# A change to a kernel

A Trainium2 kernel in raw Bass. Each change is traced through the code before it is run; then its result is given, and at the end why.

## The inputs

From the reference program:

~~~python
D_MODEL = 1024
BATCH = 1
SEQ = 512
DEPTH = 2
N_MEM = 256
BLOCK_Q = 128
MIX_WIDTH = D_MODEL
MEM_WIDTH = D_MODEL // 4
MAIN_WIDTH = MIX_WIDTH - MEM_WIDTH
MEM_HEADS = 4
MEM_DIM = MEM_WIDTH // MEM_HEADS
MLA_V = 64
MLA_HEADS = MAIN_WIDTH // MLA_V
MLA_NOPE = 64
MLA_ROPE = 32
MLA_QK = MLA_NOPE + MLA_ROPE
Q_LORA = 384
KV_LORA = 256
ROPE_THETA = 10000.0
MAX_POS_OFFSET = 4096
FOX_DIM = 64
FOX_HEADS = MAIN_WIDTH // FOX_DIM
EPS = 1e-6
N_A = (DEPTH + 1) // 2
N_B = DEPTH // 2
A_IN = Q_LORA + KV_LORA + MLA_ROPE + MEM_WIDTH + MIX_WIDTH
B_IN = 3 * MAIN_WIDTH + FOX_HEADS + MEM_WIDTH + MIX_WIDTH
CHUNK = 64
HGRN_BLOCK = 16
SB_BLOCK = 128
N_EVEN = (DEPTH + 1) // 2
N_ODD = DEPTH // 2
A_HEADS = 4
A_DK = 128
A_DV = 128
A_QK = A_HEADS * A_DK
A_V = A_HEADS * A_DV
B_HEADS = 4
B_HD = 128
B_WIDTH = B_HEADS * B_HD
P_EVEN = 2 * A_QK + 2 * A_V + 3 * B_WIDTH
MIX_EVEN = A_V + B_WIDTH
C_HEADS = 8
C_DQK = 64
C_DV = 128
C_QK = C_HEADS * C_DQK
C_V = C_HEADS * C_DV
def setup_inputs(seed=0):
    out = dict(first_inputs(seed))
    for name, value in second_inputs(seed + 1).items():
        if name != "x":
            out[name + "_2"] = value
    return out
def setup_inputs(seed=0):
    import zlib
    import numpy as np
    out = dict(_drawn_inputs(seed))
    spreads = {}
    factors = {'norm_pre': 2.839,
     'norm_post': 4.898,
     'mem_norm': 8.0,
     'q_norm_a': 6.825,
     'kv_norm_a': 4.431,
     'ada_b_2': 2.892,
     'norm_mix_g_2': 8.0,
     'norm_ffn_g_2': 8.0,
     'hgrn_norm_g_2': 8.0,
     'odd_conv_b_2': 64.0,
     'odd_norm_g_2': 64.0,
     'ffn_conv_b_2': 21.402,
     'final_g_2': 8.195,
     'odd_conv_w_2': 5.505}
    for name, (base, spread) in spreads.items():
        noise = np.random.default_rng([zlib.crc32(name.encode()), seed]).standard_normal(out[name].shape)
        drawn = base * np.exp(spread * noise) if base else spread * noise
        out[name] = jnp.asarray(drawn.astype(out[name].dtype))
    for name, factor in factors.items():
        out[name] = (out[name] * factor).astype(out[name].dtype)
    return out
~~~

## The kernel

This version passes the check below. Parts that the changes do not touch are left out, as marked.

~~~python
from contextlib import ExitStack
import numpy as np
import concourse.bass as bass
from concourse import mybir
P = 128
S = 512
NB = S // P
D = 1024
KT = D // P
M = 256
DEPTH = 2
EPS = 1e-6
# ... lines 13 to 16 left out
HD = 64
# ... lines 18 to 23 left out
GROUP = 32
RING = 3
SPLIT = 2
BY_GROUP = 5
CHUNK = 256
PIECES = 8
OUT_BY_ACT = ((0, 1, 2, 3), (0, 2))
ROT = 6
# ... lines 32 to 46 left out
VEC_ROWS = {}
for _tile, _names in enumerate([
# ... lines 49 to 55 left out
    for _n, _k in _names:
        VEC_ROWS[_n] = (_tile, _at, _k)
        _at += _k
# ... lines 59 to 65 stand in the diff
    _at += _k
C_ID, C_ONE, C_NINCL, C_NONE, C_CAUSAL, C_ROT, C_FREQ = 0, 128, 256, 384, 512, 640, 768
C_COLS = 769
HG_LEVELS = [1, 2, 4, 8, 16, 32, 64]
# ... lines 70 to 77 left out
    half = ROPE // 2
# ... lines 79 to 89 left out
    before = np.where(t <= s, -1e30, 0.0).astype(np.float32)
    return np.concatenate([c, m.reshape(P, -1), before], axis=1)
def weight_plan(a):
    def k8(name, w, lo, hi):
        v = w.rearrange("(t p) n -> p t n", p=P)
        return [(name, v[:, :, c:min(c + CHUNK, hi)], KT, min(CHUNK, hi - c)) for c in range(lo, hi, CHUNK)]
    plan = []
    ada = [("ada", c[1], KT, CHUNK) for l in range(DEPTH) for c in k8("ada", a["ada_w_2"][l], 0, 6 * D)]
    def add(chunks, behind=()):
        for n, c in enumerate(chunks):
# ... lines 100 to 112 stand in the diff
         ("q_nope", q[:, :, 6:HEADS, 0:NOPE], 3, (HEADS - 6) * NOPE)])
    kv = a["w_kv_up_a"][0].rearrange("(t p) (h n) -> p t h n", p=P, n=NOPE + HD)
    add([("kv_up", kv[:, :, :, 0:NOPE], 2, MAIN), ("kv_up", kv[:, :, :, NOPE:NOPE + HD], 2, MAIN)])
    add(k8("out_a", a["w_out"][0], 0, D), (0, 1, 1, 1))
    w = a["w_in_b"][0]
    gates = k8("in_b.gate", w, 2572, 3596)
# ... lines 119 to 123 left out
    for name, lo, behind in (("qa", 0, (0, 1)), ("fa", 512, (1, 1)), ("ia", 1024, (1, 1)), ("qb", 2048, ()), ("kb", 2560, ()),
                          ("vb", 3072, ()), ("ga", 1536, (1, 1))):
# ... lines 126 to 130 left out
        for lo, hi in FFN_PARTS:
# ... lines 132 to 148 left out
TURNED = 3
# ... lines 150 to 164 left out
        self.eng, self.seen = eng, {}
    def wait_ge(self, sem, value):
        if self.seen.get(sem.name, 0) < value:
            self.eng.wait_ge(sem, value)
            self.seen[sem.name] = value
class Chain:
    def __init__(self, eng, sem):
        self.eng, self.sem, self.n = eng, sem, 0
# ... lines 173 to 180 left out
def two_block_kernel(nc, a, out):
    plan = weight_plan(a)
    landing = []
    for n, (_, src, kt, _) in enumerate(plan):
        landing.append((landing[n - RING] if n >= RING else 0) + 16 * (kt if len(src.shape) == 4 else 1))
    with ExitStack() as ctx:
        def sb(name, shape, dt=F32):
            return ctx.enter_context(nc.sbuf_tensor(name, shape, dt))
        def sem(name):
            return ctx.enter_context(nc.semaphore(name))
        banks = [ctx.enter_context(nc.psum_tensor(f"bank{n}", [P, S], F32)) for n in range(8)]
        ssq_bank, mod_bank = banks[ROT], banks[ROT + 1]
        x = sb("x", [P, KT, S])
        ring = sb("ring", [P, RING, KT * CHUNK])
# ... lines 195 to 199 left out
        vecs = sb("vecs", [P, VEC_TILES * P])
# ... lines 201 to 204 left out
        sq = sb("sq", [P, 2, S])
# ... lines 206 to 216 left out
        wh = sb("wh", [P, SPLIT, KT * CHUNK], F32R)
        wl = sb("wl", [P, SPLIT, KT * CHUNK], F32R)
        slab = sb("slab", [P, 120 * 256])
        base = nc.sbuf_base - 120 * 1024
        def at(name, kb, *shape, dt=F32):
            return nc.alloc_sbuf_tensor_at(name, [P, *shape], dt, offset=base + int(kb * 1024))
        def pair(name, kh, kl, *shape):
            return at(name + "h", kh, *shape, dt=F32R), at(name + "l", kl, *shape, dt=F32R)
        ident = consts[:, C_ID:C_ID + P]
# ... lines 226 to 231 left out
        turned_sums = consts[:, C_CAUSAL:C_CAUSAL + 2 * SUMS]
        freq = consts[:, C_FREQ:C_FREQ + 1]
# ... lines 234 to 246 stand in the diff
        cqs, ckvs, kr = pair("cqs", 80, 86, 3, S), pair("ckvs", 92, 96, 2, S), at("kr", 100, S)
        rt, qr = at("rt", 48, 4, S), at("qr", 106, HEADS * ROPE // P, S)
# ... lines 249 to 251 left out
        qm = at("qm", 76, 2, S)
# ... lines 253 to 261 left out
        qb, kb, vb = (at(n, 48 + 8 * i, 4, S) for i, n in enumerate(("qb", "kb", "vb")))
# ... lines 263 to 290 left out
        maxima = nc.dram_tensor("maxima", (ML_HEADS, S), F32, kind="Internal").ap()
        out_n, out_tok = at("out_n", 0, KT, S), at("out_tok", 16, NB, D)
# ... lines 293 to 299 stand in the diff
        filled = sem("banks_filled")
        emptied = {"act": sem("emptied_by_act"), "dve": sem("emptied_by_dve"),
                   "scores": sem("scores_emptied_by_act")}
        sq_ready, sq_used, sq_added = sem("square_ready"), sem("square_summed"), sem("square_pair_added")
        ssq_taken, var_ready, rstd_ready = sem("ssq_taken"), sem("inverse_ready"), sem("rstd_ready")
        wh_ready, wl_ready, w_part = sem("weights_high_part"), sem("weights_low_part"), sem("chunk_part_used")
        wh_half, halved = sem("weights_high_first_half"), []
        xh_ready, xl_ready, scaled = sem("high_part"), sem("low_part"), sem("normed")
        x_added = sem("x_tile_added")
        ada_done, ada_summed, ada_kept = sem("ada_partial"), sem("ada_summed"), sem("ada_pair_kept")
# ... lines 310 to 331 left out
        first_spread = sem("first_gate_maxima_spread")
        qk_conv, qk_silu, qk_pads, pads = sem("qk_conv"), sem("qk_ready"), sem("qk_pads"), sem("conv_pads")
# ... lines 334 to 340 stand in the diff
        released, tile_chunk, mark = [], [], {}
        def wait_emptied(eng, key):
            _, owner, nth, _ = tiles[index[key]]
            eng.wait_ge(emptied[owner], nth + 1)
        def load_vectors(eng, queue):
            for name, (tile, row, k) in list(VEC_ROWS.items())[queue::3]:
                base, _, l = name.partition("/")
# ... lines 348 to 351 left out
                eng.dma_start(vec_tok[row:row + k, tile, :], src.rearrange("(r p) -> r p", p=P)).then_inc(
# ... lines 353 to 355 left out
        def _(eng):
            pe = Engine(eng)
            owned = {"act": 0, "dve": 0, "scores": 0}
            counts = {"spread": 0, "sq": 0, "sq_sum": 0, "ada": 0, "sum": 0, "hn": 0, "part": 0}
            def free(n):
                _, who, nth, _ = tiles[n]
                if who in emptied:
                    pe.wait_ge(emptied[who], nth + 1)
                else:
                    pe.wait_ge(*who)
            def bank(key, owner):
                if len(rotation) >= ROT:
                    free(rotation[-ROT])
                rotation.append(len(tiles))
                return opened(key, owner, banks[(len(rotation) - 1) % ROT])
# ... lines 371 to 377 left out
            def warm(count, aside=False, n=S):
                if not count:
                    return
                if aside:
                    pe.wait_ge(ssq_taken, counts["hn"])
                elif len(rotation) >= ROT:
                    free(rotation[-ROT])
                b = ssq_bank if aside else banks[len(rotation) % ROT]
                for _ in range(count):
                    eng.matmul(b[:, 0:n], ident, consts[:, 0:n], start=True, stop=True)
# ... lines 388 to 400 left out
            def done(ins):
                ins.then_inc(filled, 1)
            def chunk(stage):
                n = len(chunks)
                name, _, kt, cols = plan[n]
                assert name == stage, (name, stage)
                chunks.append("pe")
                while len(chunks) < len(plan) and plan[len(chunks)][0] == "ada":
                    chunks.append("ada")
                    counts["ada"] += 1
                m = len(released)
                released.append(None)
                pe.wait_ge(wl_ready, m + 1)
                return m, [v[:, m % SPLIT, 0:kt * cols].rearrange("p (t n) -> p t n", t=kt) for v in (wh, wl)]
            def chunk_done(m, part=None):
                released[m] = (filled, len(tiles)) if part is None else (w_part, part)
            def ada_sums(lag):
                while counts["sum"] + 2 <= counts["ada"] - lag:
                    j = counts["sum"]
                    pe.wait_ge(ada_done, j + 2)
                    if j:
                        pe.wait_ge(ada_kept, j // 2)
                    for n in range(2):
                        src = acc[:, (j + n) % ACC, :].rearrange("p (h g c) -> p g h c", h=2, g=NB)
                        for g in range(NB):
                            mm = eng.matmul(mod_bank[g * GROUP:(g + 1) * GROUP, SUMS * n:SUMS * (n + 1)], ones[:, 0:GROUP],
                                            src[:, g], start=True, stop=True, skip_group_check=True)
                    mm.then_inc(ada_summed, 2)
                    counts["sum"] += 2
            def three(o, ws, cols, xs, k, toks, first, last, swap=False):
                for i, (a_, b_) in enumerate(((0, 0), (0, 1), (1, 0))):
                    w, xx = ws[a_][:, k, cols], xs[b_][:, k, toks]
                    l_, r_ = (xx, w) if swap else (w, xx)
                    mm = eng.matmul(o, l_, r_, start=(first and i == 0), stop=(last and i == 2))
                return mm
            def features(key, owner, ws, cols, xs, kts, ready, n=S):
                b = bank(key, owner)
                for k in range(kts):
                    pe.wait_ge(xl_ready, SPLIT_AT[ready] + k + 1)
                    mm = three(b[0:cols.stop - cols.start, 0:n], ws, cols, xs, k, slice(0, n), k == 0, k == kts - 1)
                done(mm)
            def tokens(key, owner, ws, cols, xs, kts, blk, ready):
                b = bank(key, owner)
                pe.wait_ge(xl_ready, SPLIT_AT[ready] + kts)
                for k in range(kts):
                    mm = three(b[:, 0:cols.stop - cols.start], ws, cols, xs, k, slice(blk * P, (blk + 1) * P),
                               k == 0, k == kts - 1, swap=True)
                done(mm)
            def group_sums(src, groups, first, last):
                for g in groups:
                    mm = eng.matmul(ssq_bank[g * GROUP:(g + 1) * GROUP, 0:P], ones[:, 0:GROUP], src[:, g * P:(g + 1) * P],
                                    start=first, stop=last, skip_group_check=True)
                return mm
            def norm_spread(last_use, groups=NB):
# ... lines 455 to 457 left out
                rows = groups * GROUP
# ... lines 459 to 472 left out
            def ssq(t, total):
                i = counts["sq"]
                pe.wait_ge(sq_ready, i + 1)
                if t == 0:
                    pe.wait_ge(ssq_taken, counts["hn"])
                    counts["hn"] += 1
                group_sums(sq[:, i % 2, :], range(NB), t == 0, t == total - 1).then_inc(sq_used, 1)
                counts["sq"] += 1
            def ssq_summed():
# ... lines 482 to 485 left out
                pe.wait_ge(sq_added, counts["sq_sum"])
                group_sums(sq_sum, range(NB), True, False).then_inc(sq_used, 1)
                for t in (KT - 2, KT - 1):
                    ssq(t, KT)
            def wide(keys, owner, ws, xs, kts, ready, n=S, behind=None):
                bs = [bank(key, owner) for key in keys]
                for k in range(kts):
                    pe.wait_ge(xl_ready, SPLIT_AT[ready] + k + 1)
                    for t, b in enumerate(bs):
                        mm = three(b[:, 0:n], ws, slice(t * P, (t + 1) * P), xs, k, slice(0, n), k == 0, k == kts - 1)
                        if k == kts - 1:
                            done(mm)
                    if behind is not None:
                        behind(k)
            def project(stage, nchunks, owner, ready, xs, tok=False, lag=None, fill=0, t=0):
                warm(fill)
                for _ in range(nchunks):
                    m, ws = chunk(stage)
                    cols = ws[0].shape[2]
# ... lines 505 to 508 left out
                    elif cols == CHUNK:
                        wide([(stage, t), (stage, t + 1)], owner, ws, xs, KT, ready)
                        t += 2
                    else:
                        features((stage, t), owner, ws, slice(0, cols), xs, KT, ready)
                    chunk_done(m)
# ... lines 515 to 535 stand in the diff
                for n in range(VEC_TILES):
# ... lines 537 to 608 stand in the diff
            norm_spread((cq_normed, 5))
            ada_sums(1)
            b = bank(("krot",), "dve")
            wait_emptied(pe, ("kr",))
            done(eng.matmul(b[ropes, :], rot, kr[ropes, :], start=True, stop=True))
            project("in_a.gate", 4, "act", "x_a", xa, lag=1)
# ... lines 615 to 638 left out
            def last_values():
                value_tiles(v_tiles[5:])
                chunk_done(m)
            value_tiles(v_tiles[:5])
            mark["att0"] = len(released)
            def attention(l, projected_last):
# ... lines 645 to 651 stand in the diff
                            kd, n, at_col = (NOPE + ROPE, HD + 2)[l], keys(h, i), column(h, i)
                            first, last = i == blocks[0], i == blocks[-1]
# ... lines 654 to 656 left out
                            else:
                                g_ = h - HEADS
                                rows = slice(HD * (g_ % 2), HD * (g_ % 2) + HD)
# ... lines 660 to 954 left out
            def out_second(stage, parts, xs, ready, last, between=None):
                for c in range(4):
# ... lines 957 to 960 left out
                    else:
                        bs = [bank(stage + (2 * c + t,), "dve") for t in range(2)]
# ... lines 963 to 1026 left out
            def ml_weights(pair):
                for j in range(3):
                    bs = [bank(("qk", 2 * pair + n, j), "dve") for n in range(2)]
                    for i in range(j, NB):
                        nb, c0 = TRI_BANK[i]
                        if nb == j:
                            for n, b in enumerate(bs):
                                rows = slice(64 * n, 64 * n + 64)
# ... lines 1035 to 1101 left out
            for half in range(2):
                for j in range(NB):
                    b = bank(("out", j, half), "act" if j in OUT_BY_ACT[half] else "dve")
                    pe.wait_ge(out_normed, KT // 2 * (half + 1))
                    for k in range(4):
# ... lines 1107 to 1112 stand in the diff
            return columns.rearrange("p (j r) -> p j r", r=GROUP)[:, :, 0:heads]
        def take(eng, key, owner):
            n = index[key]
            assert tiles[n][1] == owner
            eng.wait_ge(filled, n + 1)
            return tiles[n][3]
        def peek(eng, key):
            n = index[key]
            eng.wait_ge(filled, n + 1)
            return tiles[n][3]
        def transposed(eng, who, l, h, owner):
            for g in (0, 1) if owner == "act" else (2,):
# ... lines 1125 to 1127 left out
                for i in BLOCKS[g]:
# ... lines 1129 to 1131 left out
                    rows = probsT[:, h % TURNED, (i - skip) * P:(i - skip) * P + nk * turned(h)]
                    dst = rows.rearrange("p (j n) -> p j n", j=nk)[:, :, skip * P:(skip + 1) * P]
                    ins = eng.activation(dst, src, ACT.Copy) if owner == "act" else eng.tensor_copy(dst, src)
                ins.then_inc(emptied[owner], 1)
        @block.sync
# ... lines 1137 to 1150 stand in the diff
                        eng.dma_start(dst[:, t, :].rearrange("p (h n) -> p h n", h=src.shape[2]), src[:, t]
                                      ).then_inc(landed[n % RING], 16)
                    continue
                eng.dma_start(dst, src).then_inc(landed[n % RING], 16)
            for half in range(2):
                for j in range(NB):
                    wait_emptied(sp, ("out", j, half))
                    cols = slice(half * S, (half + 1) * S)
                    eng.dma_start(out[0, j * P:(j + 1) * P, cols], out_tok[:, j, cols]).then_inc(stored, 16)
            eng.wait_ge(stored, 16 * 2 * NB)
        @block.scalar
        def _(eng):
            act = Engine(eng)
# ... lines 1164 to 1170 stand in the diff
            eng.dma_start(pos_i[:, :], a["positions"][0].partition_broadcast(P)).then_inc(loaded_p, 16)
            def split_weights(upto):
# ... lines 1173 to 1179 stand in the diff
                    eng.activation(wh[:, m % SPLIT, h:w], ring[:, n % RING, h:w], ACT.Copy).then_inc(wh_ready, 1)
                    used["w"] += 1
            def split_half(m):
                n = pe_at[m]
                act.wait_ge(*released[m - SPLIT])
                act.wait_ge(landed[n % RING], landing[n])
                h = plan[n][2] * plan[n][3] // 2
                eng.activation(wh[:, m % SPLIT, 0:h], ring[:, n % RING, 0:h], ACT.Copy).then_inc(wh_half, 1)
                halved.append(m)
            def empty(key, out, func=ACT.Copy, part=None, owner="act", **kw):
                split_weights(tile_chunk[index[key]] + 2)
                b = take(act, key, owner)
                eng.activation(out, b[:, :] if part is None else b[part], func, **kw).then_inc(emptied[owner], 1)
            def high(src, dst, sem_in=None, value=0):
                if sem_in is not None:
                    act.wait_ge(sem_in, value)
                eng.activation(dst, src, ACT.Copy).then_inc(xh_ready, 1)
            def high_normed(tmp, dst, ts=range(KT)):
                for t in ts:
                    used["n"] += 1
                    high(tmp[:, t % 2, :], dst[0][:, t, :], scaled, used["n"])
            def square(src, t=None):
# ... lines 1202 to 1204 left out
                eng.activation(sq[:, i % 2, :], src, ACT.Square).then_inc(sq_ready, 1)
# ... lines 1206 to 1212 left out
            def root(rows=P):
                k = used["norm"]
                act.wait_ge(var_ready, k + 1)
                v = var[0:rows, k % 2, :] if k == BY_GROUP else roots[0:rows, k % 2, :]
                eng.activation(v, v, ACT.Sqrt).then_inc(rstd_ready, 1)
                used["norm"] += 1
            def load_roots():
                chain.link(eng.activation(early[:, :], ones[:, 0:1], ACT.Sqrt))
            def load_exponentials():
# ... lines 1222 to 1259 stand in the diff
            for t in range(5):
# ... lines 1261 to 1281 stand in the diff
            for t in range(3):
                high(cq[:, t, :], cqs[0][:, t, :], cq_normed, t + 1)
            for t in range(2):
                high(ckv[:, t, :], ckvs[0][:, t, :], cq_normed, 3 + t + 1)
            eng.activation(cs[:, :], vecs[:, 0:KT], ACT.Silu).then_inc(cs_ready, 1)
# ... lines 1287 to 1291 left out
            for name, dst in (("q", qf), ("k", kf)):
                for h in range(0, HEADS, 2):
# ... lines 1294 to 1296 left out
                    eng.activation(dst[0:NOPE, h + 1, :], b[NOPE:P, :], ACT.Copy).then_inc(emptied["act"], 1)
# ... lines 1298 to 1383 left out
            half_bank = (slice(0, P), slice(0, CHUNK))
# ... lines 1385 to 1608 left out
        def _(eng):
# ... lines 1610 to 1621 left out
            def ada_steps(count):
                for _ in range(count):
# ... lines 1624 to 1631 left out
                    for k in range(1, KT):
                        ins = eng.scalar_tensor_tensor(out=s, in0=w[:, k, :], scalar=cs[:, k:k + 1], in1=s,
# ... lines 1634 to 1639 left out
            def add_squares(pair):
                i = used["squares"]
                dve.wait_ge(sq_ready, i + 2)
                if pair == 0:
                    ins = eng.tensor_tensor(sq_sum[:, :], sq[:, i % 2, :], sq[:, (i + 1) % 2, :], ALU.add)
                else:
                    dve.wait_ge(sq_added, used["pairs"])
                    chain.link(eng.tensor_tensor(sq_sum[:, :], sq_sum[:, :], sq[:, i % 2, :], ALU.add))
                    ins = eng.tensor_tensor(sq_sum[:, :], sq_sum[:, :], sq[:, (i + 1) % 2, :], ALU.add)
# ... lines 1649 to 1651 left out
            def inverse(count, width, groups=NB, squares=None):
# ... lines 1653 to 1658 left out
                rows = slice(0, groups * GROUP)
# ... lines 1660 to 1672 left out
            def root_of(k):
                return peek(dve, ("rs", k))
            def scale_by(k, src, dst, gains, ready, n=S):
                rs = root_of(k)
# ... lines 1677 to 1682 left out
            def low(src, dst, shift=None):
                used["x"] += 1
                dve.wait_ge(xh_ready, used["x"])
                hi, lo = dst
                hi = hi.bitcast(F32)
                if shift is None:
                    eng.tensor_tensor(lo, src, hi, ALU.subtract).then_inc(xl_ready, 1)
                else:
                    eng.scalar_tensor_tensor(out=lo, in0=src, scalar=shift, in1=hi, op0=ALU.add, op1=ALU.subtract
                                             ).then_inc(xl_ready, 1)
# ... lines 1693 to 1695 left out
            def normed_split(gains, tmp, dst, shifts=None, summed=False):
# ... lines 1697 to 1700 left out
                rs = root_of(used["norm"] - 1)
                def tail(t):
                    low(tmp[:, t % 2, :], (dst[0][:, t, :], dst[1][:, t, :]), None if shifts is None else shifts[t])
                for t, g in enumerate(gains):
                    if t >= 2:
                        dve.wait_ge(xl_ready, used["x"])
                    eng.scalar_tensor_tensor(out=tmp[:, t % 2, :], in0=x[:, t, :], scalar=g, in1=rs[:, :],
                                             op0=ALU.mult, op1=ALU.mult).then_inc(scaled, 1)
                    if t >= 1:
                        tail(t - 1)
                tail(KT - 1)
# ... lines 1712 to 1742 stand in the diff
            sr, cr = sin[:, :], cos[:, :]
            chain.link(eng.tensor_copy(pr, pos_i[:, :]))
# ... lines 1745 to 1747 left out
            chain.link(eng.tensor_scalar(tr, tr, magic, None, ALU.subtract))
# ... lines 1749 to 1755 left out
            chain.link(eng.tensor_scalar(cr, sr, float(np.pi / 2), None, ALU.add))
            chain.link(eng.tensor_scalar(tr, cr, float(np.pi), 2 * float(np.pi), ALU.is_gt, ALU.mult))
# ... lines 1758 to 1763 stand in the diff
            eng.tensor_copy(identb[:, :], ident).then_inc(const_ready, 1)
            eng.tensor_copy(causal[:, :], consts[:, C_CAUSAL:C_CAUSAL + P]).then_inc(const_ready, 1)
            inverse(3, Q_LORA)
            inverse(2, KV_LORA)
            scale_by(2, cq, cq, [vec("q_norm_a", t) for t in range(3)], cq_normed)
            scale_by(3, ckv, ckv, [vec("kv_norm_a", t) for t in range(2)], cq_normed)
# ... lines 1770 to 1775 left out
            def turned_parts(key, src, par, rows):
                b = take(dve, key, "dve")
                dve.wait_ge(sin_ready, 2)
                eng.tensor_tensor(rt[rows, par, :], b[rows, :], sin[rows, :], ALU.mult).then_inc(emptied["dve"], 1)
                chain.link(eng.tensor_tensor(rt[rows, 2 + par, :], src, cos[rows, :], ALU.mult))
                wait_emptied(dve, key)
            dve.wait_ge(xl_ready, used["x"])
            turned_parts(("krot",), kr[ropes, :], 1, ropes)
            eng.tensor_tensor(kr[ropes, :], rt[ropes, 1, :], rt[ropes, 3, :], ALU.add).then_inc(kr_ready, 1)
# ... lines 1785 to 1842 left out
            def out_first(l):
# ... lines 1844 to 1848 left out
                rs = root_of(used["norm"] - 1)
# ... lines 1850 to 1855 left out
                        eng.scalar_tensor_tensor(out=xb[1][:, t - 2, :], in0=x[:, t - 2, :], scalar=vec("norm_pre", KT + t - 2),
                                                 in1=xb[0][:, t - 2, :].bitcast(F32), op0=ALU.mult, op1=ALU.subtract
                                                 ).then_inc(xl_ready, 1)
# ... lines 1859 to 2002 left out
            def softplus(h):
# ... lines 2004 to 2006 left out
                for j in range(3):
# ... lines 2008 to 2011 left out
                    ins = eng.scalar_tensor_tensor(out=soft[:, c], in0=b[:, 0:n], scalar=0.0, in1=lnb[:, c],
# ... lines 2013 to 2088 left out
            for t in range(KT):
# ... lines 2090 to 2093 left out
                for k in range(1, 4):
                    ins = eng.scalar_tensor_tensor(out=u, in0=qk_raw[:, t, k:k + S], scalar=wcol(k, t), in1=u,
# ... lines 2096 to 2109 left out
            for pair in range(ML_HEADS // 2):
                dve.wait_ge(dec_masked, 2 * pair + 2)
                for j in range(3):
                    for h in (2 * pair, 2 * pair + 1):
# ... lines 2114 to 2117 left out
                        eng.scalar_tensor_tensor(out=W[:, c], in0=b[:, 0:n], scalar=64.0 ** -0.5, in1=W[:, c],
                                                 op0=ALU.mult, op1=ALU.mult).then_inc(emptied["dve"], 1)
            ds, rs = den_sq, head_rs
# ... lines 2121 to 2140 left out
            normed(3, D, x, out_n, [vec("final_g_2", t) for t in range(KT)], out_normed, squares=2)
            for half in range(2):
                for j in range(NB):
                    if j not in OUT_BY_ACT[half]:
                        empty(("out", j, half), out_tok[:, j, half * S:(half + 1) * S])
        @block.gpsimd
# ... lines 2147 to 2153 stand in the diff
                    n = pe_at[m]
                    w = plan[n][2] * plan[n][3]
                    h = w // 2 if m in halved else 0
                    if h:
                        pool.wait_ge(wh_half, halved.index(m) + 1)
                        eng.tensor_tensor(wl[:, m % SPLIT, 0:h], ring[:, n % RING, 0:h],
                                          wh[:, m % SPLIT, 0:h].bitcast(F32), ALU.subtract)
                    pool.wait_ge(wh_ready, m + 1)
                    eng.tensor_tensor(wl[:, m % SPLIT, h:w], ring[:, n % RING, h:w],
                                      wh[:, m % SPLIT, h:w].bitcast(F32), ALU.subtract).then_inc(wl_ready, 1)
# ... lines 2164 to 2166 left out
            wait_emptied(pool, ("xT", KT - 1))
            eng.dma_start(masks_f[:], a["const_f32"][:, C_COLS:]).then_inc(loaded_masks, 16)
# ... lines 2169 to 2173 left out
            def low_piece(m, i):
                n = pe_at[m]
                w = plan[n][2] * plan[n][3] // PIECES
                cols = slice(i * w, (i + 1) * w)
                pool.wait_ge(wh_ready, m + 1)
                ins = eng.tensor_tensor(wl[:, m % SPLIT, cols], ring[:, n % RING, cols],
# ... lines 2180 to 2287 left out
~~~

## The check

Each version is built for the chip and then run in the instruction-level simulator with its race detector on. The run must end, and the outputs must be finite and agree with the reference within bounds. A version can fail by a data race, a semaphore race, a deadlock, NaN or inf, wrong values, a read of memory that it has not written, or a refusal by the build. The simulator fills memory that was never written with NaN and refuses most reads of bytes that still belong to an earlier tile. The race detector takes semaphore waits and drains, with what follows from them, as order. Queue order serves between TensorE's matmuls and transposes, except in the row-tile case below; on another engine it does not order a compute instruction's write after an earlier compute instruction's read, whatever the distance. It also counts as data races, when nothing orders them, two engines on one PSUM bank and 32-partition quadrant, reads included; two matmuls from different row tiles of one tiling mode into one bank and quadrant; and two Pool instructions in which different Q7 cores both read or both write the same 16 partitions, the cores being counted from each operand's start partition. A wait on an engine's compute instruction covers its earlier compute instructions. Most reads of SBUF or PSUM bytes last written under another tensor's name are refused, padding included.

## Change 1, to the kernel above

~~~diff
--- before.py
+++ after.py
@@ -59,7 +59,7 @@
 VEC_TILES = 4
 SHARED = ((), (1, 3, 5))
 SPLIT_AT, _at = {}, 0
-for _n, _k in [("mem", 8), ("x_a", 8), ("cq", 3), ("ckv", 2), ("y_a", 8), ("x_b", 8), ("y_b", 8), ("x_even", 8),
+for _n, _k in [("x_a", 8), ("mem", 8), ("cq", 3), ("ckv", 2), ("y_a", 8), ("x_b", 8), ("y_b", 8), ("x_even", 8),
                ("y_even", 8), ("x_ffn0", 8), ("ffn0/0", 12), ("ffn0/1", 10), ("x_odd", 8), ("y_odd", 8),
                ("x_ffn1", 8), ("ffn1/0", 12), ("ffn1/1", 10)]:
     SPLIT_AT[_n] = _at
@@ -100,13 +100,12 @@
             plan.append(c)
             for _ in range(behind[n] if n < len(behind) else 0):
                 plan.append(ada.pop(0))
-    for l in range(DEPTH):
-        add(k8("mem.v", a["w_mem_kv"][l], M, 2 * M))
-    for l in reversed(range(DEPTH)):
-        add(k8("mem.k", a["w_mem_kv"][l], 0, M))
     w = a["w_in_a"][0]
-    add(k8("in_a.cq", w, 0, 256) + k8("in_a.cq", w, 256, 512) + k8("in_a.kr", w, 512, 672)
-        + k8("in_a.qm", w, 672, 928))
+    add(k8("in_a.cq", w, 0, 256) + k8("in_a.cq", w, 256, 512) + k8("in_a.kr", w, 512, 672))
+    for name, lo in (("mem.v", M), ("mem.k", 0)):
+        for l in range(DEPTH):
+            add(k8(name, a["w_mem_kv"][l], lo, lo + M))
+    add(k8("in_a.qm", w, 672, 928))
     add(k8("in_a.gate", w, 928, 1952))
     q = a["w_q_up_a"][0].rearrange("(t p) (h n) -> p t h n", p=P, n=NOPE + ROPE)
     add([("q_rope", q[:, :, :, NOPE:], 3, HEADS * ROPE), ("q_nope", q[:, :, 0:6, 0:NOPE], 3, 6 * NOPE),
@@ -234,13 +233,11 @@
         sq_sum = at("sq_sum", 110, S)
         km = at("km", 112, DEPTH, 2, M)
         vm = at("vm", 116, DEPTH, 2, M)
-        x_tok, m_tok, vec_tok = at("x_tok", 32, NB, D), at("m_tok", 48, 2, D), at("vec_tok", 56, VEC_TILES, P)
-        masks_f, ktok = at("masks_f", 40, (len(HG_LEVELS) + 2) * P), at("ktok", 32, 2, S)
-        kwl, kwh = (at(n, kb, DEPTH, KT * CHUNK, dt=F32R) for n, kb in (("kwl", 48), ("kwh", 64)))
-        mem_n = at("mem_n", 64, KT, M)
-        mh, ml = pair("mem", 80, 88, KT, M)
+        x_tok, m_tok, vec_tok = at("x_tok", 32, NB, D), at("m_tok", 88, 2, D), at("vec_tok", 56, VEC_TILES, P)
+        masks_f = at("masks_f", 40, (len(HG_LEVELS) + 2) * P)
+        mem_n = at("mem_n", 80, KT, M)
+        mh, ml = pair("mem", 64, 72, KT, M)
         xa = pair("xa", 0, 16, KT, S)
-        tmp_a = at("tmp_a", 106, 2, S)
         pos_i, posf, turn = at("pos_i", 96, S, dt=I32), at("posf", 98, S), at("turn", 100, S)
         cos, sin = at("cos", 102, S), at("sin", 104, S)
         cq, ckv = at("cq", 48, 3, S), at("ckv", 54, 2, S)
@@ -293,7 +290,8 @@
         def vec(name, n=0):
             tile, row, _ = VEC_ROWS[name]
             return vecs[:, tile * P + row + n:tile * P + row + n + 1]
-        loaded_x, loaded_m, loaded_masks = sem("loaded_x"), sem("loaded_m"), sem("loaded_masks")
+        loaded_x = [sem("loaded_x_first_half"), sem("loaded_x_second_half")]
+        loaded_m, loaded_masks = sem("loaded_m"), sem("loaded_masks")
         loaded_c, loaded_p = sem("loaded_constants"), sem("loaded_positions")
         loaded_v = [sem("vectors_by_act"), sem("vectors_by_pool"), sem("vectors_by_sync")]
         landed = [sem(f"chunk_landed{n}") for n in range(RING)]
@@ -334,7 +332,6 @@
         f_scaled, silu_done, rs_kept = sem("forget_rows_biased"), sem("gate_silu"), sem("row_scales_kept")
         x_shared = sem("residual_added_by_pool")
         post_scaled, mem_normed, cq_normed = sem("post_scaled"), sem("mem_normed"), sem("cq_normed")
-        mem_high, mem_low = sem("memory_weights_high"), sem("memory_weights_low")
         conv_ready, gelu_ready = sem("conv_ready"), sem("gelu_ready")
         stored, out_normed = sem("stored"), sem("out_normed")
         tiles, index, chunks, rotation = [], {}, [], []
@@ -515,21 +512,6 @@
                     if lag is not None:
                         ada_sums(lag)
             pe.wait_ge(loaded_c, 16)
-            pe.wait_ge(loaded_m, 16)
-            def joint(name, ws, b, ks):
-                o = name[:, :].rearrange("p (l n) -> p l n", l=DEPTH)
-                for k in ks:
-                    pe.wait_ge(xl_ready, SPLIT_AT["mem"] + k + 1)
-                    mm = three(o, ws, slice(None), (mh, ml), k, slice(b * P, (b + 1) * P), k == 0, k == KT - 1, swap=True)
-                return mm
-            def both(w):
-                return w[:, :, :].rearrange("p l (t n) -> p t l n", t=KT)
-            for k in range(0, KT, 2):
-                b = bank(("mT", k), "dve")
-                for j in range(4):
-                    t = eng.transpose(b[:, j * P:(j + 1) * P],
-                                      m_tok[:, j % 2, (k + j // 2) * P:(k + j // 2 + 1) * P], ident)
-                done(t)
             def turn_vectors():
                 for queue in range(3):
                     pe.wait_ge(loaded_v[queue], 16 * len(list(VEC_ROWS)[queue::3]))
@@ -537,72 +519,69 @@
                     rows = max(r + k for t, r, k in VEC_ROWS.values() if t == n)
                     b = bank(("vec", n), "dve")
                     done(eng.transpose(b[:, 0:rows], vec_tok[0:rows, n, :], ident[0:rows, 0:rows]))
-            for k in range(4):
-                if k == 2:
-                    turn_vectors()
-                i = counts["sq"]
-                pe.wait_ge(sq_ready, i + 1)
-                group_sums(sq[:, i % 2, 0:M], range(2), k == 0, False)
-                group_sums(sq[:, i % 2, M:2 * M], range(2), False, k == 3).then_inc(sq_used, 1)
-                counts["sq"] += 1
-            counts["hn"] += 1
-            warm(2, n=S // 2)
-            norm_spread((mem_normed, KT), 2)
-            warm(7, n=S // 2)
-            for _ in range(2 * DEPTH):
-                chunks.append("mem")
-            bs = [bank(("vm", b), "act") for b in range(2)]
-            pe.wait_ge(mem_low, DEPTH)
+            def turn_memory():
+                pe.wait_ge(loaded_m, 16)
+                for k in range(0, KT, 2):
+                    b = bank(("mT", k), "dve")
+                    for j in range(4):
+                        t = eng.transpose(b[:, j * P:(j + 1) * P],
+                                          m_tok[:, j % 2, (k + j // 2) * P:(k + j // 2 + 1) * P], ident)
+                    done(t)
+            def sum_memory():
+                pe.wait_ge(ssq_taken, counts["hn"])
+                for k in range(4):
+                    i = counts["sq"]
+                    pe.wait_ge(sq_ready, i + 1)
+                    group_sums(sq[:, i % 2, 0:M], range(2), k == 0, False)
+                    group_sums(sq[:, i % 2, M:2 * M], range(2), False, k == 3).then_inc(sq_used, 1)
+                    counts["sq"] += 1
+                counts["hn"] += 1
             for k in range(KT):
-                for b in range(2):
-                    mm = joint(bs[b], (both(wh), both(wl)), b, (k,))
-                    if k == KT - 1:
-                        done(mm)
-            mark["mem.v"] = len(tiles)
-            pe.wait_ge(loaded_x, 16)
-            for k in range(KT):
+                pe.wait_ge(loaded_x[k // 4], 16)
                 b = bank(("xT", k), "dve")
                 for j in range(NB):
                     t = eng.transpose(b[:, j * P:(j + 1) * P], x_tok[:, j, k * P:(k + 1) * P], ident)
                 done(t)
+                if k == 3:
+                    turn_vectors()
                 if k >= 2:
                     ssq(k - 2, KT)
             for k in range(KT - 2, KT):
                 ssq(k, KT)
-            pe.wait_ge(mem_low, 2 * DEPTH)
-            for b in range(2):
-                done(joint(bank(("ktok", b), "act"), (both(kwh), both(kwl)), b, range(KT)))
-                if b == 0:
-                    norm_spread((scaled, KT))
-            def turn_keys():
-                for l in range(DEPTH):
-                    kb_ = bank(("kT", l), "act")
-                    for b in range(2):
-                        wait_emptied(pe, ("ktok", b))
-                    for c in range(2):
-                        for b in range(2):
-                            t = eng.transpose(kb_[:, (2 * c + b) * P:(2 * c + b + 1) * P],
-                                              ktok[:, b, (2 * l + c) * P:(2 * l + c + 1) * P], ident)
-                    done(t)
-            for c in range(2):
-                m, ws = chunk("in_a.cq")
-                wide([("cq", 2 * c + t) for t in range(2)], "act", ws, xa, KT, "x_a")
-                chunk_done(m)
-                if c == 0:
-                    turn_keys()
-                ada_sums(1)
+            warm(2, n=S // 2)
+            norm_spread((scaled, KT))
+            warm(3, n=S // 2)
+            m, ws = chunk("in_a.cq")
+            wide([("cq", t) for t in range(2)], "act", ws, xa, KT, "x_a")
+            chunk_done(m)
+            turn_memory()
+            m, ws = chunk("in_a.cq")
+            features(("cq", 2), "act", ws, slice(0, P), xa, KT, "x_a")
+            sum_memory()
+            features(("cq", 3), "act", ws, slice(P, 2 * P), xa, KT, "x_a")
+            chunk_done(m)
             m, ws = chunk("in_a.kr")
             features(("cq", 4), "act", ws, slice(0, P), xa, KT, "x_a")
-            for t in range(2):
-                ssq(t, 3)
+            norm_spread((mem_normed, KT), 2)
             features(("kr",), "act", ws, slice(P - NOPE, P + ROPE), xa, KT, "x_a")
             chunk_done(m)
-            ssq(2, 3)
-            ada_sums(1)
+            for l in range(DEPTH):
+                m, ws = chunk("mem.v")
+                for b in range(2):
+                    tokens(("vm", l, b), "act", ws, slice(0, M), (mh, ml), KT, b, "mem")
+                chunk_done(m)
+                for t in ((0, 1), (2,))[l]:
+                    ssq(t, 3)
+            for l in range(DEPTH):
+                m, ws = chunk("mem.k")
+                for t in range(2):
+                    features(("km", l, t), "act", ws, slice(t * P, (t + 1) * P), (mh, ml), KT, "mem", n=M)
+                chunk_done(m)
+                if l == 0:
+                    for t in range(2):
+                        ssq(t, 2)
             m, ws = chunk("in_a.qm")
             features(("in_a.qm", 0), "act", ws, slice(0, P), xa, KT, "x_a")
-            for t in range(2):
-                ssq(t, 2)
             norm_spread((cq_normed, 3))
             features(("in_a.qm", 1), "act", ws, slice(P, 2 * P), xa, KT, "x_a")
             chunk_done(m)
@@ -645,7 +624,7 @@
                 def scores(h):
                     if h == HEADS:
                         wait_emptied(pe, (("in_a.qm", "in_b.qm")[l], 1))
-                        wait_emptied(pe, ("kT", DEPTH - 1))
+                        wait_emptied(pe, ("km", DEPTH - 1, 1))
                     for g, blocks in enumerate(BLOCKS):
                         b = bank(("s", l, h, g), "act")
                         for i in blocks:
@@ -1107,6 +1086,8 @@
                         t = eng.transpose(b[:, k * P:(k + 1) * P], out_n[:, 4 * half + k, j * P:(j + 1) * P], ident)
                     done(t)
             assert len(chunks) == len(plan)
+        def xa_tmp(t):
+            return (mod_bank, ssq_bank)[t % 2][:, :]
         def odd_y_of(h):
             return og[:, h, :] if h < 2 else tiles[index[("yb", h)]][3][:, :]
         def heads_of(columns, heads):
@@ -1137,14 +1118,16 @@
         def _(eng):
             sp = Engine(eng)
             eng.dma_start(consts[:, :], a["const_f32"][:, 0:C_COLS]).then_inc(loaded_c, 16)
-            eng.dma_start(m_tok[:], a["mem"][0].rearrange("(b p) d -> p b d", p=P)).then_inc(loaded_m, 16)
+            for half in range(2):
+                cols = slice(half * S, (half + 1) * S)
+                eng.dma_start(x_tok[:, :, cols], a["x"][0][:, cols].rearrange("(b p) d -> p b d", p=P)).then_inc(loaded_x[half], 16)
             load_vectors(eng, 2)
             for n, (name, src, kt, cols) in enumerate(plan):
-                if n == DEPTH:
-                    eng.dma_start(x_tok[:], a["x"][0].rearrange("(b p) d -> p b d", p=P)).then_inc(loaded_x, 16)
+                if n == 2:
+                    eng.dma_start(m_tok[:], a["mem"][0].rearrange("(b p) d -> p b d", p=P)).then_inc(loaded_m, 16)
                 if n >= RING:
                     user = chunks[n - RING]
-                    sp.wait_ge({"pe": wl_ready, "ada": ada_done, "mem": mem_low}[user], chunks[:n - RING + 1].count(user))
+                    sp.wait_ge({"pe": wl_ready, "ada": ada_done}[user], chunks[:n - RING + 1].count(user))
                 dst = ring[:, n % RING, 0:kt * cols].rearrange("p (t n) -> p t n", t=kt)
                 if len(src.shape) == 4:
                     for t in range(kt):
@@ -1164,7 +1147,7 @@
             chain = Chain(eng, act_step)
             used = {"sq": 0, "norm": 0, "w": 0, "n": 0, "added": 0, "summed": 0}
             sq_free = []
-            pe_at = [n for n, c in enumerate(plan) if c[0] not in ("ada", "mem.v", "mem.k")]
+            pe_at = [n for n, c in enumerate(plan) if c[0] != "ada"]
             load_vectors(eng, 0)
             eng.dma_start(bf[0:HEADS, 0:1], a["b_f"].rearrange("a h -> h a")).then_inc(loaded_p, 16)
             eng.dma_start(bf[0:16, 1:2], a["odd_gate_b_2"].rearrange("a h -> h a")).then_inc(loaded_p, 16)
@@ -1173,7 +1156,8 @@
                 while used["w"] < min(upto, len(released)):
                     m = used["w"]
                     n = pe_at[m]
-                    act.wait_ge(*(released[m - SPLIT] if m >= SPLIT else (filled, mark["mem.v"])))
+                    if m >= SPLIT:
+                        act.wait_ge(*released[m - SPLIT])
                     act.wait_ge(landed[n % RING], landing[n])
                     w = plan[n][2] * plan[n][3]
                     h = w // 2 if m in halved else 0
@@ -1222,38 +1206,20 @@
                 chain.link(eng.activation(early[:, :], ones[:, 0:1], ACT.Exp))
             act.wait_ge(loaded_c, 16)
             load_roots()
-            def split_memory(n, dst):
-                act.wait_ge(landed[n % RING], landing[n])
-                eng.activation(dst, ring[:, n % RING, :], ACT.Copy).then_inc(mem_high, 1)
             def square_memory(k):
                 wait_emptied(act, ("mT", 2 * k))
                 square(mem_n[:, 2 * k:2 * k + 2, :])
-            def empty_memory(key, out):
-                b = take(act, key, "act")
-                eng.activation(out, b[:, :].rearrange("p (l n) -> p l n", l=DEPTH), ACT.Copy).then_inc(emptied["act"], 1)
-            for k in range(4):
-                square_memory(k)
-            split_memory(0, wh[:, 0, :])
-            root(2 * GROUP)
-            split_memory(1, wh[:, 1, :])
-            for t in range(KT):
-                high(mem_n[:, t, :], mh[:, t, :], mem_normed, t + 1)
-            split_memory(2, kwh[:, 1, :])
-            act.wait_ge(xl_ready, SPLIT_AT["mem"] + KT)
-            split_memory(3, kwh[:, 0, :])
-            for b in range(2):
-                empty_memory(("vm", b), vm[:, :, b, :])
             for k in range(KT):
                 wait_emptied(act, ("xT", k))
                 square(x[:, k, :])
                 if k == 3:
                     split_weights(1)
-            split_weights(2)
             root()
-            empty_memory(("ktok", 0), ktok[:, 0, :].rearrange("p (l n) -> p l n", l=DEPTH))
-            high_normed(tmp_a, xa, range(4))
-            empty_memory(("ktok", 1), ktok[:, 1, :].rearrange("p (l n) -> p l n", l=DEPTH))
-            high_normed(tmp_a, xa, range(4, KT))
+            for t in range(KT):
+                used["n"] += 1
+                high(xa_tmp(t), xa[0][:, t, :], scaled, used["n"])
+                if t == 1:
+                    split_weights(2)
             def square_lora(t):
                 wait_emptied(act, ("cq", t))
                 square(cq[:, t, :] if t < 3 else ckv[:, t - 3, :])
@@ -1261,21 +1227,32 @@
                 dst = cq[:, t, :] if t < 3 else ckv[:, t - 3, :]
                 empty(("cq", t), dst)
                 if t == 1:
-                    for l in range(DEPTH):
-                        empty(("kT", l), km[:, l, :, :].rearrange("p c m -> p (c m)"))
+                    for k in range(4):
+                        square_memory(k)
+                if t == 2:
+                    root(2 * GROUP)
+                if t == 3:
                     act.wait_ge(angle_ready, 1)
                     eng.activation(sin[:, :], sin[:, :], ACT.Sin).then_inc(sin_ready, 1)
                     eng.activation(cos[:, :], cos[:, :], ACT.Sin).then_inc(sin_ready, 1)
                     load_roots()
-                if t == 2:
-                    for u in range(2):
-                        square_lora(u)
-            for t in range(2, 4):
+            for t in range(KT):
+                high(mem_n[:, t, :], mh[:, t, :], mem_normed, t + 1)
+            for t in range(2):
                 square_lora(t)
             empty(("kr",), kr[ropes, :], part=(ropes, slice(0, S)))
-            square_lora(4)
+            half_bank = (slice(0, P), slice(0, M))
+            for l in range(DEPTH):
+                for b in range(2):
+                    empty(("vm", l, b), vm[:, l, b, :], part=half_bank)
+                for t in ((2,), (3, 4))[l]:
+                    square_lora(t)
+            for l in range(DEPTH):
+                for t in range(2):
+                    empty(("km", l, t), km[:, l, t, :], part=half_bank)
+                if l == 0:
+                    root()
             split_weights(tile_chunk[index[("in_a.qm", 0)]] + 2)
-            root()
             root()
             for t in range(2):
                 empty(("in_a.qm", t), qm[:, t, :])
@@ -1712,31 +1689,25 @@
             def empty(key, out, part=None):
                 b = take(dve, key, "dve")
                 eng.tensor_copy(out, b[:, :] if part is None else b[part]).then_inc(emptied["dve"], 1)
-            for k in range(0, KT, 2):
-                empty(("mT", k), mem_n[:, k:k + 2, :].rearrange("p k m -> p (k m)"))
-            for n in range(VEC_TILES):
-                rows = max(r + k for t, r, k in VEC_ROWS.values() if t == n)
-                empty(("vec", n), vecs[:, n * P:n * P + rows], (slice(0, P), slice(0, rows)))
+            for k in range(KT):
+                empty(("xT", k), x[:, k, :])
+                if k == 3:
+                    for n in range(VEC_TILES):
+                        rows = max(r + k_ for t, r, k_ in VEC_ROWS.values() if t == n)
+                        empty(("vec", n), vecs[:, n * P:n * P + rows], (slice(0, P), slice(0, rows)))
             wait_emptied(dve, ("vec", VEC_TILES - 1))
-            def low_memory(n, hi, lo):
-                dve.wait_ge(mem_high, n + 1)
-                eng.tensor_tensor(lo, ring[:, n % RING, :], hi.bitcast(F32), ALU.subtract).then_inc(mem_low, 1)
-            inverse(4, D, 2)
-            low_memory(0, wh[:, 0, :], wl[:, 0, :])
+            inverse(KT, D)
             rs = root_of(used["norm"] - 1)
             for t in range(KT + 1):
                 if t < KT:
-                    eng.scalar_tensor_tensor(out=mem_n[:, t, :], in0=mem_n[:, t, :], scalar=vec("mem_norm", t),
-                                             in1=rs[:, 0:M], op0=ALU.mult, op1=ALU.mult).then_inc(mem_normed, 1)
-                if t == 1:
-                    low_memory(1, wh[:, 1, :], wl[:, 1, :])
+                    if t >= 2:
+                        dve.wait_ge(xl_ready, used["x"])
+                    eng.scalar_tensor_tensor(out=xa_tmp(t), in0=x[:, t, :], scalar=vec("norm_pre", t), in1=rs[:, :],
+                                             op0=ALU.mult, op1=ALU.mult).then_inc(scaled, 1)
                 if t >= 1:
-                    low(mem_n[:, t - 1, :], (mh[:, t - 1, :], ml[:, t - 1, :]))
-            low_memory(2, kwh[:, 1, :], kwl[:, 1, :])
-            low_memory(3, kwh[:, 0, :], kwl[:, 0, :])
-            for k in range(KT):
-                empty(("xT", k), x[:, k, :])
-            normed_split([vec("norm_pre", t) for t in range(KT)], tmp_a, xa)
+                    low(xa_tmp(t - 1), (xa[0][:, t - 1, :], xa[1][:, t - 1, :]))
+            for k in range(0, KT, 2):
+                empty(("mT", k), mem_n[:, k:k + 2, :].rearrange("p k m -> p (k m)"))
             dve.wait_ge(loaded_p, 48)
             pr = posf[:, :]
             tr = turn[:, :]
@@ -1758,6 +1729,14 @@
             chain.link(eng.tensor_tensor(cr, cr, tr, ALU.subtract))
             eng.tensor_scalar(cr, cr, lim, -lim, ALU.min, ALU.max)
             eng.tensor_scalar(sr, sr, lim, -lim, ALU.min, ALU.max).then_inc(angle_ready, 1)
+            inverse(4, D, 2)
+            rs = root_of(used["norm"] - 1)
+            for t in range(KT + 1):
+                if t < KT:
+                    eng.scalar_tensor_tensor(out=mem_n[:, t, :], in0=mem_n[:, t, :], scalar=vec("mem_norm", t),
+                                             in1=rs[:, 0:M], op0=ALU.mult, op1=ALU.mult).then_inc(mem_normed, 1)
+                if t >= 1:
+                    low(mem_n[:, t - 1, :], (mh[:, t - 1, :], ml[:, t - 1, :]))
             dve.wait_ge(loaded_masks, 16)
             eng.tensor_copy(masks[:, :], masks_f[:, 0:(len(HG_LEVELS) + 1) * P]).then_inc(const_ready, 1)
             eng.tensor_copy(not_before[:, :], masks_f[:, (len(HG_LEVELS) + 1) * P:]).then_inc(const_ready, 1)
@@ -2147,7 +2126,7 @@
         def _(eng):
             pool = Engine(eng)
             low_done = [0]
-            pe_at = [n for n, c in enumerate(plan) if c[0] not in ("ada", "mem.v", "mem.k")]
+            pe_at = [n for n, c in enumerate(plan) if c[0] != "ada"]
             def low_weights(upto):
                 while low_done[0] < min(upto, len(released)):
                     m = low_done[0]
~~~

### Trace

1. Hunks in order.
- `SPLIT_AT`: "x_a" at 0, "mem" at 8; "cq" stays 16, "ckv" 19.
- Plan: cq, cq, kr, mem.v l0/l1, mem.k l0/l1, qm, gate; still no ada chunk there.
- Layout: `m_tok` 88–96 KiB, `mem_n` 80–88, `mh` 64–72, `ml` 72–80; `ktok`, `kwl`, `kwh`, `tmp_a` go.
- Semaphores: `loaded_x` becomes two; `mem_high`, `mem_low` go.
- PE: x first, memory chunks go through `chunk`, `tokens`, `features`; `scores` waits on ("km", 1, 1).
- `xa_tmp` alternates `mod_bank` (bank 7) and `ssq_bank` (bank 6).
- Sync queue, ACT, DVE and `pe_at` follow that order.

2. Is the plan consumed in its order? PE calls `chunk` for cq, cq, kr, then mem.v l=0,1, mem.k l=0,1, then qm. The list matches, and `reversed` is gone from both sides. `k8(name, ..., lo, lo + M)` gives one chunk of 256. Sync at n=3 waits for `wl_ready` >= 1, since `chunks[0]` is "pe". The four added PE chunks shift m by an even number, so `m % SPLIT` keeps its slot later. n in the ring keeps its total order.

3. `split_weights` drops the first wait for m=0 and m=1. Who else touched `wh` or `wl` before? Only the removed joint code did; `landed` orders the ring reads. Closed.

4. Do layouts overlap while live? `x_tok` is 32–48; `masks_f` 40–44.5 loads after `wait_emptied(pool, ("xT", KT - 1))`. `vec_tok` 56–58 lies under `ckv` 54–58, but ACT writes `ckv[:, 1, :]`, the part at 56–58, after cq tile 4 is filled, long after the vec transposes on PE. `kr` 100–102 lies over `turn`: ACT waits for `angle_ready` at t==3 before the kr copy, and the last read of `turn` is chained before that increment. `qm` 76–80 lies over `ml`: ACT takes the qm tile, filled by PE after every mem matmul. `cqs` 80–92 and `ckvs` 92–100 lie over `mem_n`, `m_tok`, `pos_i` and `posf`; ACT writes only after `cq_normed`, which DVE raises after the memory lows, and DVE lows follow `xh_ready`. All are ordered.

5. Do the split counters agree? DVE lows: eight x_a, eight memory, then cq and ckv; ACT highs go the same way. `xl_ready` thresholds are 1..8 for x_a and 16 for `tokens` of memory. Norms: x is 0, mem 1, cq 2, ckv 3 in `inverse`, `root`, `norm_spread` alike; `scale_by(2` and `scale_by(3` keep their indices. `inverse` counts 8, 4, 3, 2 equal the `sq_used` increments in PE order.

6. `xa_tmp` in PSUM is the new hazard. Operands: `in0=x` in SBUF, `in1=rs` in PSUM, output fp32 PSUM; `low` has PSUM `src` and SBUF `hi`. The Trainium skill's PSUM page allows VectorE one PSUM tensor input and 4-byte writes, so both are legal.
First trips: t=0 writes bank 7, `scaled`=1. t=1 writes bank 6, `scaled`=2, then low(0) waits for `xh_ready` 1, so ACT is finished in bank 7 while it may read bank 6. t=2 waits for `xl_ready` 1, rewrites bank 7, then low(1) waits for `xh_ready` 2. In the middle, t=4 waits for `xl_ready` 3, meaning low(2) and ACT's read of bank 7 are over. The last trip, t=8, runs only low(7), in bank 6. No two engines meet in one bank.

7. Is bank 6 safe around it? DVE reads the x sums in `inverse`, then writes bank 6 at t=1; queue order would not serve for this. Before t=0, DVE waits through `root_of` for the rs tile, which PE made after `rstd_ready`, after `var_ready`. That round trip covers the read. Afterwards `sum_memory` on PE starts bank 6 again, following `wide`, which waited for `xl_ready` 8. Its first matmul per quadrant has start, so values left by DVE are not added. Bank 7 is next used by `ada_sums`, later on PE. The Trainium skill warns that any two engines in one bank and quadrant collide; here each change of engine has a wait.

8. Deadlock: rotation. xT0–3 take banks 0–3, vec0–3 take 4,5,0,1, xT4–7 take 2–5, rs0 0, cq0 1, cq1 2, mT 3,4,5,0, cq2 1, cq3 2, cq4 3, rs1 4, kr 5, vm 0–3, km 4,5,0,1, qm0 2, rs2 3, qm1 4, rs3 5. DVE empties xT0–3, vec, xT4–7, mT: the opening order. `warm(2)` uses bank 0 after vec2 is freed, `warm(3)` bank 1 after vec3.

9. Deadlock: ACT against PE. At t==1 ACT squares memory, needing mT emptied by DVE, which follows the x lows only. The buffer of two makes the third memory square need PE's first memory sum (the wait itself is in left-out lines). PE reaches it after cq2, whose bank 1 was freed at ACT t=0 and whose weights were split by `split_weights(2)`. Then `root(2 * GROUP)` needs `inverse(4, D, 2)`, after the angles on DVE; these wait only for `loaded_p`. PE needs weight chunk 2 for cq4: ACT splits it at or before `empty(("cq", 2)`, ahead of that root. rs1 follows, DVE norms memory, and ACT highs wait for `mem_normed`. No cycle.

10. Next: ssq(0, 3) on PE needs `ssq_taken` 2, given by DVE, and square_lora 0, which ACT issues before kr. square_lora(4) needs lora sum 1 or 2; PE gives both by the end of mem.v l=1, whose weights ACT splits at vm(0,0). ssq(0, 2) needs `ssq_taken` 3, from `inverse(3, Q_LORA)` after `loaded_masks`; Pool issues that DMA after xT7, with some Pool lines left out. The two lora roots come after km l=0 and after km l=1, neither ahead of its sums.

11. Values: formerly `km` for (l, c) held features c by tokens b; `features(("km", l, t)` yields 128 features by 256 tokens in `km[:, l, t, :]`, the same. `vm[:, l, b, :]` gets tokens b by 256 features, as before. `half_bank` is P by 256 with M or CHUNK. The one wait on ("km", 1, 1) also covers `vm`, emptied earlier by ACT.

12. x loads in halves: k=0..3 read columns 0–511 behind `loaded_x[0]`, k=4..7 the rest behind `loaded_x[1]`. Each semaphore has one DMA, so 16 is unambiguous. No unwritten read.

13. Weighing: no fault is found. Left-out lines (`norm_spread`, `inverse`, the Pool start, any other use of removed names) are the remaining doubt. The riskiest new access is DVE's write of `ssq_bank` through `xa_tmp(1)`; `rs = root_of(used["norm"] - 1)` closes it before and PE's `xl_ready` wait in `wide` after. The forecast is a pass.

Verdict before the run: it passes the check (chance of passing: 85 in 100).

### Result

The version passed the check. It also gave the right result on a Trainium2 chip.

## Why change 1 passed

A near version failed with a semaphore race:

~~~text
SemaphoreRace: PE (I-152) waits for semaphore $100 loaded_x >= 16, which can be met by SP (I-10119) (incremented it to 16) and also by SP (I-10120) (incremented it to 32): on hardware the wait may pass after either.
~~~

From that version to this one:

~~~diff
--- before.py
+++ after.py
@@ -291,5 +291,6 @@
             tile, row, _ = VEC_ROWS[name]
             return vecs[:, tile * P + row + n:tile * P + row + n + 1]
-        loaded_x, loaded_m, loaded_masks = sem("loaded_x"), sem("loaded_m"), sem("loaded_masks")
+        loaded_x = [sem("loaded_x_first_half"), sem("loaded_x_second_half")]
+        loaded_m, loaded_masks = sem("loaded_m"), sem("loaded_masks")
         loaded_c, loaded_p = sem("loaded_constants"), sem("loaded_positions")
         loaded_v = [sem("vectors_by_act"), sem("vectors_by_pool"), sem("vectors_by_sync")]
@@ -537,5 +538,5 @@
                 counts["hn"] += 1
             for k in range(KT):
-                pe.wait_ge(loaded_x, 16 * (1 + k // 4))
+                pe.wait_ge(loaded_x[k // 4], 16)
                 b = bank(("xT", k), "dve")
                 for j in range(NB):
@@ -1120,5 +1121,5 @@
             for half in range(2):
                 cols = slice(half * S, (half + 1) * S)
-                eng.dma_start(x_tok[:, :, cols], a["x"][0][:, cols].rearrange("(b p) d -> p b d", p=P)).then_inc(loaded_x, 16)
+                eng.dma_start(x_tok[:, :, cols], a["x"][0][:, cols].rearrange("(b p) d -> p b d", p=P)).then_inc(loaded_x[half], 16)
             load_vectors(eng, 2)
             for n, (name, src, kt, cols) in enumerate(plan):
~~~

The easiest place to break was the x load, now two transfers issued back to back by SP. PE starts the transposes for `k` = 0 to 3 once the first half has landed. `loaded_x = [sem("loaded_x_first_half"), sem("loaded_x_second_half")]` with `.then_inc(loaded_x[half], 16)` and `pe.wait_ge(loaded_x[k // 4], 16)` keeps that right: each semaphore has a single DMA, so 16 has one meaning.

The near version put both halves on one `loaded_x` and waited `16 * (1 + k // 4)`. Its message names PE (I-152) waiting for >= 16, which SP I-10119 or SP I-10120 could meet. That is the wait for `k` = 0 to 3. The wait for 32 needs both transfers whole and is not reported.

The rule comes from the message and from the DMA page of the Trainium skill: two DMAs in flight on one semaphore add their engines' increments together, so 16 may arrive before the first has fully landed. PE could then transpose stale `x_tok` columns. The near version on a chip: not run.

`xa_tmp` in banks 6 and 7 was another place that could break. ACT's wait on `scaled` and `low`'s wait on `xh_ready` keep DVE and ACT out of one bank together, and `dve.wait_ge(xl_ready, used["x"])` before each reuse orders DVE's rewrite after its own read.

The trace in hindsight. Step 12 decided it: "Each semaphore has one DMA, so 16 is unambiguous" is exactly what the near version lacked. Steps 6 and 7 rightly close the PSUM reuse.

A false step. Step 3 says "Only the removed joint code did" of earlier users of `wh` and `wl`; `joint` only read them, while the removed `split_memory(0, wh[:, 0, :])` and `low_memory(0, wh[:, 0, :], wl[:, 0, :])`, with their second calls, wrote them. All of it is removed, so the closing stands.

Steps 8 and 9 rested on left-out lines: `norm_spread` opening one bank each time, the waits in `square`, and part of the angle code. The pass settles those doubts for the simulator, and the chip run gave the right result.

To carry over. When one DMA is split into several and a reader starts on the first part, check that each part has its own semaphore, or that the later parts' increments are ordered after the wait or after the increments it counts; otherwise a smaller threshold on a shared one does not identify which transfer landed.
